# A change to a kernel

A Trainium2 kernel in raw Bass. Each change is traced through the code before it is run; then its result is given, and at the end why.

## The inputs

From the reference program:

~~~python
D_MODEL = 1024
BATCH = 1
SEQ = 256
DEPTH = 2
HEAD_DIM = 64
ROPE_THETA = 500000.0
ROPE_FRAC = 4
EPS = 1e-6
Q_BLOCK = 128
A_WIDTH = D_MODEL // 2
A_GROUPS = 4
A_GDIM = A_WIDTH // A_GROUPS
A_CHUNK = 128
B_HEADS = 8
B_QK_DIM = 32
B_V_DIM = 2 * B_QK_DIM
B_WIDTH = B_HEADS * B_V_DIM
C_WIDTH = D_MODEL // 2
C_KERNEL = 31
D_HEADS = 8
D_KV_GROUPS = 2
D_WIDTH = D_HEADS * HEAD_DIM
CMP_BLOCK = 32
CMP_STRIDE = 16
CMP_HIDDEN = 2 * HEAD_DIM
SLC_BLOCK = 64
SLC_TOPK = 16
WINDOW = 512
MEM_TOKENS = 256
M_HEADS = 4
M_WIDTH = M_HEADS * HEAD_DIM
MIX_WIDTH = A_WIDTH + B_WIDTH + M_WIDTH
EVEN_SPLITS = (A_WIDTH, A_WIDTH, A_WIDTH,
               2 * B_HEADS * B_QK_DIM, 2 * B_HEADS * B_QK_DIM, B_WIDTH, B_WIDTH,
               M_WIDTH, M_WIDTH)
ODD_SPLITS = (C_WIDTH, C_WIDTH, C_WIDTH,
              D_WIDTH, 6 * D_KV_GROUPS * HEAD_DIM, 3 * D_HEADS, D_WIDTH,
              M_WIDTH, M_WIDTH)
EVEN_IN = sum(EVEN_SPLITS)
ODD_IN = sum(ODD_SPLITS)
D_RNN = D_MODEL
def setup_inputs(seed=0):
    out = dict(first_inputs(seed))
    for name, value in second_inputs(seed + 1).items():
        if name != "x":
            out[name + "_2"] = value
    return out
def setup_inputs(seed=0):
    import zlib
    import numpy as np
    out = dict(_drawn_inputs(seed))
    spreads = {}
    factors = {'mem_norm': 7.841,
     'l0_a_vnorm': 4.243,
     'l0_b_qnorm': 2.963,
     'l0_b_knorm': 2.703,
     'l0_b_lk1': 2.986,
     'l0_b_lq2': 8.0,
     'l0_b_subln': 3.196,
     'l0_m_qnorm': 8.0,
     'l0_m_knorm': 8.0,
     'l1_c_conv_b': 3.689,
     'l1_c_norm': 3.106,
     'l1_d_qnorm': 7.143,
     'l1_d_knorm': 7.319,
     'l1_d_cmp_pos_k': 8.0,
     'l1_d_cmp_pos_v': 8.0,
     'l1_m_qnorm': 8.0,
     'l1_m_knorm': 8.0,
     'norm_mix_g_2': 2.896,
     'norm_ffn_g_2': 3.319,
     'lru_ba_2': 8.0,
     'lru_bx_2': 5.959,
     'kv_ada_b_2': 6.417,
     'kv_norm_g_2': 8.0,
     'mla_kv_latent_g_2': 8.0,
     'mla_q_latent_g_2': 8.0,
     'final_g_2': 2.812}
    for name, (base, spread) in spreads.items():
        noise = np.random.default_rng([zlib.crc32(name.encode()), seed]).standard_normal(out[name].shape)
        drawn = base * np.exp(spread * noise) if base else spread * noise
        out[name] = __import__('jax').numpy.asarray(drawn.astype(out[name].dtype))
    for name, factor in factors.items():
        out[name] = (out[name] * factor).astype(out[name].dtype)
    return out
~~~

## The kernel

This version passes the check below. Parts that the changes do not touch are left out, as marked.

~~~python
import math
from contextlib import ExitStack
import numpy as np
import concourse.bass as bass
from concourse import mybir
F32 = mybir.dt.float32
F32R = mybir.dt.float32r
I32 = mybir.dt.int32
U32 = mybir.dt.uint32
ALU = mybir.AluOpType
ACT = mybir.ActivationFunctionType
AX = mybir.AxisListType
P = 128
S = 256
NT = S // P
D = 1024
KD = D // P
# ... lines 18 to 20 left out
B_HEADS, B_DK, B_DV = 8, 32, 64
M_HEADS, HD = 4, 64
D_HEADS, D_GROUPS = 8, 2
A_GROUPS = 4
C_KERNEL, C_BLOCKS = 31, 4
CMP_BLOCK, CMP_STRIDE = 32, 16
N_CMP = (S - CMP_BLOCK) // CMP_STRIDE + 1
MIX = 1280
KMIX = MIX // P
LAM_INIT = 0.8 - 0.6 * math.exp(-0.3)
ROPE_THETA, ROPE_THETA_2 = 500000.0, 10000.0
EVEN_IN, ODD_IN = 4096, 3864
# ... lines 33 to 36 left out
PEER_HEADS, N_KEYS, TOPK = 8, 128, 16
SLOTS = PEER_HEADS * TOPK
TWO_PI = 2.0 * math.pi
EVEN_RANGES = [(0, 1024, "gelu_tanh"), (1024, 1536, "silu"), (1536, 3072, "copy"), (3072, 3584, "silu"),
# ... lines 41 to 62 left out
        self.own, self.counts, self.eng = own, counts, None
    def on(self, eng):
        self.eng = eng
        return self
    def __call__(self, ins, sem=None, wait=True):
        sem = self.own if sem is None else sem
# ... lines 69 to 74 left out
def build(nc, I, out, upto=99):
    ctx = ExitStack()
    counts = {}
    lasting = lambda name: ctx.enter_context(nc.semaphore(name))
    of_stage, cleared = [], []
    def sem(name):
        of_stage.append(nc.alloc_semaphore(name))
        return of_stage[-1]
# ... lines 83 to 97 left out
    at = [BASE]
# ... lines 99 to 107 left out
    GM = place("gain_mod", [P, 5, KD])
    ident = place("ident", [P, P])
# ... lines 110 to 116 left out
    at[0] = AUX
# ... lines 118 to 120 left out
    HT = place("h_t", [P, KD, S])
# ... lines 122 to 124 left out
    PANELS = at[0]
# ... lines 126 to 130 left out
    def C(name, i=0, n=1):
        return COLS[:, col[name] + i:col[name] + i + n]
    SLOT = KMIX * 512 * 4
    WORK = max(PANELS + 2 * SLOT, RINGS + 53248)
    WORK_END = WORK + N_KEYS * S * 4
    assert WORK_END <= TOP, (WORK_END, TOP)
    slots = [nc.alloc_sbuf_tensor_at(f"panel{i}", [P, SLOT // 4], F32, offset=o)
             for i, o in enumerate((PANELS, PANELS + SLOT, WORK_END - SLOT))]
# ... lines 139 to 150 left out
    zone = Zone()
    bank_pair = nc.alloc_psum_tensor("bank_pair", [P, 2, 512], F32)
    banks = [bank_pair[:, i, :] for i in range(2)] + [nc.alloc_psum_tensor(f"bank{i}", [P, 512], F32) for i in range(2, 8)]
# ... lines 154 to 156 left out
    acc_ready = lasting("acc_ready")
# ... lines 158 to 174 left out
    ODD_PANELS = ((0, 512), (512, 512), (1536, 512), (2048, 512), (2560, 512), (3352, 512), (3072, 280), (1024, 512))
# ... lines 176 to 220 left out
    def wait_panel(pe, i):
        pe.wait_ge(loaded[i % 3], dma_value[i])
    owners = []
    def acc_bank(g):
        return banks[g % 4]
    def wait_acc_free(pe, g):
        if g >= 4:
            o = owners[g - 4]
            pe.wait_ge(acc_free[o], owners[:g - 3].count(o))
# ... lines 230 to 240 left out
        for _ in range(n):
# ... lines 242 to 256 left out
        def load(self, sp, steps):
            while self.loads < min((self.steps_planned + steps) // 2 + 3, self.total // 2):
                q = self.loads
                if q >= 3:
                    sp.wait_ge(mod_used, q - 2)
                sp.dma_start(mod_ring[:, q % 3, :], mod_tiles[q]).then_inc(mod_loaded[q % 3], 16)
                self.loads += 1
            self.steps_planned += steps
        def add(self, f, dve, steps):
            for _ in range(min(steps, self.total - self.steps)):
                q = self.steps // 2
                if self.steps % 2:
                    dve.wait_ge(mod_loaded[q % 3], 16 * (q // 3) + 16)
                    w = mod_ring[:, q % 3, :]
                    f(nc.vector.scalar_tensor_tensor(w, w, 1.0, CROW[:, :], ALU.mult, ALU.mult,
                                                     accum_out=MOD[:, q:q + 1]), mod_used)
                self.steps += 1
    modulation = Modulation()
    def project(name, lhs, evac, owner, K=KD, width=None, chunks=None, ahead=3, mod_steps=0,
                beside=None, norm_next=False):
        if not stage():
            return
        ps = pn[name]
# ... lines 280 to 285 left out
        owners.extend(owner(i, t) for i, _, _, _, t in todo)
        m0 = modulation.steps
        plan = mod_steps if type(mod_steps) is list else [mod_steps] * len(todo)
        before = lambda j: m0 + sum(plan[:max(j, 0)])
# ... lines 290 to 324 left out
    def project_split(name, src, evac, owner, K=KD, parts=None, mod_steps=0, norm_next=False):
# ... lines 326 to 329 left out
        ps = pn[name]
# ... lines 331 to 335 left out
        src_high, src_low, w_high, w_low, used = (
            sem(f"split{n}_{x}") for x in ("src_high", "src_low", "w_high", "w_low", "used"))
# ... lines 338 to 416 left out
        zone.at = mark
    def project_rows(name, rows, order, evac, normed_at, gains=None, gated=False, ready=None, at_act=None, at_dve=None,
# ... lines 419 to 424 left out
        ps = pn[name]
# ... lines 426 to 436 left out
        turned, src_high, src_low, w_high, w_low, used = (
            sem(f"rows{n}_{x}") for x in ("turned", "src_high", "src_low", "w_high", "w_low", "used"))
# ... lines 439 to 462 left out
        with StageBlock() as block:
# ... lines 464 to 470 left out
            def _(pe):
                def turn(m):
                    if m - 4 >= plain:
                        pe.wait_ge(src_low, m - 3 - plain)
                    elif m >= 4:
                        pe.wait_ge(src_high, m - 3)
                    if m in ready:
                        pe.wait_ge(*ready[m])
                    for t in range(NT):
                        last = nc.tensor.transpose(banks[4 + m % 4][:, t * P:(t + 1) * P], rows(order[m], t), ident[:, :])
                    last.then_inc(turned, 1)
                for m in range(3):
                    turn(m)
                for q, (i, m) in enumerate(slices):
# ... lines 485 to 494 left out
                    else:
# ... lines 496 to 501 left out
                        high, low = ring[:, n % 4, 0, :], ring[:, n % 4, 1, :]
# ... lines 503 to 574 left out
        zone.at = mark
        return xn
    def project_t(name, w_of, groups, ks, rhs, evac, owner, ahead=3, mod_steps=0):
        if not stage():
            return
        ps = pn[name]
# ... lines 581 to 622 left out
    def inverse_root(f, v, y, t, mean_done, root_done, eng, done=None):
# ... lines 624 to 641 left out
    def turned_rows(xn, jobs):
        n = Stage.count
        tr_done, turned_act, turned_dve = (sem(f"norm{n}_{x}") for x in ("transposed", "turned_act", "turned_dve"))
        def on_act(act):
            for k in range(1, KD, 2):
                act.wait_ge(tr_done, k + 1)
                got = banks[4 + k % 4][:, 0:S]
                for d, mult, add in jobs:
                    if add is None:
                        ins = nc.scalar.activation(d[:, k, :], got, ACT.Copy, scale=mult[:, k:k + 1])
                    else:
                        ins = nc.scalar.activation(d[:, k, :], got, ACT.Identity, scale=mult[:, k:k + 1], bias=add[:, k:k + 1])
                    ins.then_inc(turned_act, 1)
        def on_dve(dve):
            for k in range(0, KD, 2):
                dve.wait_ge(tr_done, k + 1)
                got = banks[4 + k % 4][:, 0:S]
                for d, mult, add in jobs:
                    if add is None:
                        ins = nc.vector.tensor_scalar(d[:, k, :], got, mult[:, k:k + 1], None, ALU.mult)
                    else:
                        ins = nc.vector.tensor_scalar(d[:, k, :], got, mult[:, k:k + 1], add[:, k:k + 1], ALU.mult, ALU.add)
                    ins.then_inc(turned_dve, 1)
        def there(eng, k):
            eng.wait_ge(turned_act if k % 2 else turned_dve, len(jobs) * (k // 2 + 1))
        def turn(pe, k):
            if k >= 4:
                there(pe, k - 4)
            for t in range(NT):
                last = nc.tensor.transpose(banks[4 + k % 4][:, t * P:(t + 1) * P], xn[:, t, k * P:(k + 1) * P], ident[:, :])
            last.then_inc(tr_done, 1)
        def ahead(pe, k):
            if k == 0:
                for m in range(3):
                    turn(pe, m)
            there(pe, k)
        def behind(pe, k):
            if k + 3 < KD:
                turn(pe, k + 3)
        return on_act, on_dve, there, ahead, behind
# ... lines 682 to 739 left out
        at, c = [], 0
        for src, _, _, _ in todo:
# ... lines 742 to 791 left out
    def ropes(f, eng, todo, half, tmp):
        before = None
        room = tmp.shape[1] // 2
        used = [0, 0]
# ... lines 796 to 817 left out
    def attention(steps, score_banks=(0, 1, 6, 7), beside=None):
# ... lines 819 to 838 left out
        with StageBlock() as block:
            @block.tensor
            def _(pe):
                for s in range(N + VALUE):
# ... lines 843 to 866 left out
                    if s >= VALUE:
# ... lines 868 to 871 left out
                        for x in range(rows(w)):
                            tiles = w["nk"][x] // P
# ... lines 874 to 916 left out
                    f(nc.vector.tensor_tensor_reduce(out, got, mask, scale=-w["scale"], scalar=3.0e38, op0=ALU.add, op1=ALU.min,
                                                     accum_out=neg_max[:, u % 16:u % 16 + 1]), maxed, wait=False)
# ... lines 919 to 966 left out
        zone.at = mark
# ... lines 968 to 1024 left out
    def first_block():
# ... lines 1026 to 1030 left out
        ps = pn["mkv"]
# ... lines 1032 to 1035 left out
        src_high, src_low, w_high, w_low, used = (sem(f"first_{x}") for x in ("src_high", "src_low", "w_high", "w_low", "used"))
# ... lines 1037 to 1048 left out
        with StageBlock() as block:
# ... lines 1050 to 1067 left out
            def _(pe):
                def turn(who, lo, hi):
                    _, _, done, _, _ = jobs[who]
                    if lo == 0:
                        pe.wait_ge(ident_ready, 1)
                        pe.wait_ge(done["normed_dve"], 1)
                        pe.wait_ge(done["normed_act"], 1)
                    for k in range(lo, hi):
                        if k >= 4:
                            pe.wait_ge(done["copied_act" if k % 2 else "copied_dve"], k // 2 - 1)
                        elif who == "x":
                            pe.wait_ge(of_mem["copied_act" if k % 2 else "copied_dve"], KD // 2)
                        for t in range(NT):
                            last = nc.tensor.transpose(banks[4 + k % 4][:, t * P:(t + 1) * P], xn[:, t, k * P:(k + 1) * P],
                                                       ident[:, :])
                        last.then_inc(done["turned"], 1)
                turn("mem", 0, 4)
                for q in range(2 * KD):
# ... lines 1086 to 1089 left out
                    high, low = ring[:, q % 4, 0, :], ring[:, q % 4, 1, :]
# ... lines 1091 to 1106 left out
            def _(act):
# ... lines 1108 to 1119 left out
                def scale(who):
# ... lines 1121 to 1168 left out
            def _(dve):
# ... lines 1170 to 1180 left out
                def scale(who):
# ... lines 1182 to 1244 left out
    def ranges_evac(dst, ranges, width):
        def evac(f, who, i, t, bank, free):
            c0 = i * 512
            n = min(512, width - c0)
            parts = [(max(a, c0), min(b, c0 + n), fn) for a, b, fn in ranges if max(a, c0) < min(b, c0 + n)]
            for j, (a, b, fn) in enumerate(parts):
                last = j == len(parts) - 1
                if who == "v":
                    ins = nc.vector.tensor_copy(dst[:, t, a:b], bank[:, a - c0:b - c0])
                else:
                    ins = nc.scalar.activation(dst[:, t, a:b], bank[:, a - c0:b - c0], FUNCS[fn])
                f(ins, free if last else None, wait=False)
# ... lines 1257 to 1271 left out
    def add_to_x(gate=None):
        def evac(f, who, i, t, bank, free, x_done=None):
            xs = X[:, t, i * 512:(i + 1) * 512]
            if gate is None:
                f(nc.vector.tensor_tensor(xs, bank[:, :], xs, ALU.add), free)
            else:
                tmp = gate[1][:, 0:512]
                f(nc.vector.tensor_tensor(tmp, bank[:, :], gate[0][:, i * 512:(i + 1) * 512], ALU.mult), free)
                f(nc.vector.tensor_tensor(xs, tmp, xs, ALU.add), x_done)
        return evac
    MIX_ORDER = (0, 1, 2, 3, 8, 9, 4, 5, 6, 7)
    zone.at = behind_rows
# ... lines 1284 to 1301 left out
    MQT = lambda h, t: P0[:, t, 2048 + h * P:2048 + (h + 1) * P]
# ... lines 1303 to 1307 left out
    def even_input():
# ... lines 1309 to 1311 left out
        ps = pn["even_in"]
# ... lines 1313 to 1316 left out
        src_high, src_low, w_high, w_low, used = (sem(f"even_{x}") for x in ("src_high", "src_low", "w_high", "w_low", "used"))
# ... lines 1318 to 1344 left out
        def wait_used(eng, q):
# ... lines 1346 to 1348 left out
            else:
                eng.wait_ge(used, i * (KD - 1) + k + 1)
        at = {}
        def dve_work(f, dve):
# ... lines 1353 to 1380 left out
            f(v.tensor_tensor(lam[:, 2:3], lam[:, 1:2], lam[:, 0:1], ALU.subtract), wait=False)
# ... lines 1382 to 1385 left out
            for b, batch in enumerate(batches):
# ... lines 1387 to 1425 left out
                if b == 0:
                    for e in batch:
# ... lines 1428 to 1437 left out
                        f(v.tensor_tensor(x1, tmp[0], tmp[1], ALU.subtract), normed[0], wait=False)
# ... lines 1439 to 1453 left out
        with StageBlock() as block:
# ... lines 1455 to 1462 left out
            def _(dve):
# ... lines 1464 to 1467 left out
                for q, (i, k) in enumerate(slices):
                    if i == 0:
                        dve.wait_ge(src_high, k + 1)
                        nc.vector.tensor_tensor(HTL[:, k, :], HT[:, k, :], HTH[:, k, :].bitcast(F32), ALU.subtract)\
                            .then_inc(src_low, 1)
# ... lines 1473 to 1476 left out
                    if q:
                        dve.wait_ge(w_high, q)
                        w = slots[ps[i] % 3][:, k * 512:(k + 1) * 512]
                        nc.vector.tensor_tensor(ring[:, q % 4, 1, :], w, ring[:, q % 4, 0, :].bitcast(F32), ALU.subtract)\
                            .then_inc(w_low, 1)
# ... lines 1482 to 1506 left out
            def _(pe):
                def turn(name):
                    if name == "normed2":
                        pe.wait_ge(mem_normed, 1)
                        for l in range(2):
                            for b in range(2):
                                for t in range(NT):
                                    c = (2 * b + t) * P
                                    last = nc.tensor.transpose(banks[4 + l][:, c:c + P],
                                                               P0[:, t, MEM_K + 256 * l + b * P:MEM_K + 256 * l + (b + 1) * P],
                                                               ident[:, :])
                            last.then_inc(mem_turned, 1)
                    if name == "normed0":
                        pe.wait_ge(mem_copied, 2)
                        pe.wait_ge(normed[0], 4 * NT)
                        for i, a in enumerate((1536, 2048)):
                            for t in range(NT):
                                for b in range(4):
                                    last = nc.tensor.transpose(banks[4 + 2 * i + t][:, b * P:(b + 1) * P],
                                                               P0[:, t, a + b * P:a + (b + 1) * P], ident[:, :])
                                last.then_inc(qk_turned, 1)
                    if name == "normed1":
                        pe.wait_ge(normed[1], 2 * NT)
                        pe.wait_ge(qk_copied, 2)
                        for t in range(NT):
                            for b in range(2):
                                last = nc.tensor.transpose(banks[4][:, (2 * t + b) * P:(2 * t + b + 1) * P],
                                                           P0[:, t, 3584 + b * P:3584 + (b + 1) * P], ident[:, :])
                        last.then_inc(mq_turned, 1)
                        pe.wait_ge(masked, 1)
                        pe.wait_ge(qk_copied, 4)
                        for t in range(NT):
                            for g in range(A_GROUPS):
                                last = nc.tensor.matmul(banks[5 + t][:, g * P:(g + 1) * P], wst[:, g, :],
                                                        P0[:, t, 512 + g * P:512 + (g + 1) * P], start=True, stop=True)
                            last.then_inc(z_done, 1)
                for q, (i, k) in enumerate(slices):
# ... lines 1544 to 1548 left out
                    if q == 0:
# ... lines 1550 to 1553 left out
                        last.then_inc(used, 1)
                        continue
                    if i == 0:
                        pe.wait_ge(src_low, k + 1)
                    pe.wait_ge(w_low, q)
                    high, low = ring[:, q % 4, 0, :], ring[:, q % 4, 1, :]
                    for t in range(NT):
# ... lines 1561 to 1564 left out
                        if k == KD - 1:
                            last.then_inc(acc_ready, 1)
                    if k < KD - 1:
                        last.then_inc(used, 1)
# ... lines 1569 to 1571 left out
            def _(act):
                f = act_f.on(act)
                evac = ranges_evac(P0, EVEN_RANGES, EVEN_IN)
                def evacuate(i):
                    for t in range(NT):
                        act.wait_ge(acc_ready, g0 + 2 * i + t + 1)
# ... lines 1578 to 1593 left out
                def copy_mem():
                    for l in range(2):
                        act.wait_ge(mem_turned, l + 1)
                        nc.scalar.activation(MKT[:, l, :, :].rearrange("p b s -> p (b s)"), banks[4 + l][:, :], ACT.Copy,
                                             scale=C("mem_k_gain", l)).then_inc(mem_copied, 1)
# ... lines 1599 to 1623 left out
                for q, (i, k) in enumerate(slices):
# ... lines 1625 to 1639 left out
                    if i == 0:
                        nc.scalar.activation(HTH[:, k, :], HT[:, k, :], ACT.Copy).then_inc(src_high, 1)
# ... lines 1642 to 1645 left out
                    if q:
                        w = slots[ps[i] % 3][:, k * 512:(k + 1) * 512]
                        nc.scalar.activation(ring[:, q % 4, 0, :], w, ACT.Copy).then_inc(w_high, 1)
# ... lines 1649 to 1677 left out
        zone.at = mark
    even_input()
    steps = []
    for h in range(B_HEADS):
        for t in range(NT):
            nk = (t + 1) * P
            steps.append(dict(qT=[QT[:, 2 * h + m, t * P:(t + 1) * P] for m in range(2)],
                              kT=[KT((2 * h + m) // 4, t + 1) for m in range(2)], nk=[nk, nk],
                              v=[[P0[:, k, 2560 + h * B_DV:2560 + (h + 1) * B_DV] for k in range(t + 1)]] * 2,
                              scale=B_DK ** -0.5, mask=causal[:, S - nk:S], lam=lam[:, 2:3], coef=None,
# ... lines 1688 to 1719 left out
        zone.at = subln_end
# ... lines 1721 to 1724 left out
    odd_rows = even_output()
    zone.at = keep_first
# ... lines 1727 to 1729 left out
    odd_mix_end = zone.at
# ... lines 1731 to 1743 left out
    def conv_tile(name, shape):
        nonlocal conv_room
        t = nc.alloc_sbuf_tensor_at(name, shape, F32, offset=conv_room)
# ... lines 1747 to 1749 left out
    CT = conv_tile("conv_in_t", [P, C_BLOCKS, PAD + S])
    CY = conv_tile("conv_out_t", [P, C_BLOCKS, S])
# ... lines 1752 to 1757 stand in the diff
    HID = zone("cmp_hidden", [P, 2, D_GROUPS, N_CMP])
    HIDV = zone("cmp_hidden_heads", [P, D_HEADS, CMP_STRIDE])
# ... lines 1760 to 1763 left out
    PC = zone("cmp_probs", [P, NT, D_HEADS, CMP_STRIDE])
# ... lines 1765 to 1777 stand in the diff
            return
        ps, pc = pn["odd_in"], pn["cmp"][0]
        gc = first_group[pc]
        owners.extend("a" * 2 * (len(ps) + 1))
        group = lambda j: first_group[ps[j // 2]] + j % 2
        evacuated = lambda j: owners[:group(j) + 1].count("a")
        hidden_done = owners[:gc + 2].count("a")
        (cleared_d, glu_done, glu_turned, conv_in, raw_doubled, raw_turned, raw_copied, operand_ready, hid_spread, k_cmp_done,
         k_cmp_copied, v_cmp_done, v_cmp_stored, q_turned, q_copied, k_turned, k_copied, m_turned, k_cmp_turned, conv_done,
         conv_turned) = (
            sem(f"odd_{x}") for x in (
                "cleared", "glu_done", "glu_turned", "conv_in", "raw_doubled", "raw_turned", "raw_copied", "operand_ready",
                "hidden_spread", "k_cmp_done", "k_cmp_copied", "v_cmp_done", "v_cmp_stored", "q_turned", "q_copied", "k_turned",
# ... lines 1791 to 1797 stand in the diff
        COLS0, COLS1, M_COL, C_COL = slice(0, 24), slice(24, 34), 24, 32
        with StageBlock() as block:
# ... lines 1800 to 1807 stand in the diff
            def _(pe):
                def beside(j):
                    if j == 4:
                        for t in range(NT):
                            pe.wait_ge(glu_done, 1)
                            for b in range(C_BLOCKS):
                                last = nc.tensor.transpose(banks[6 + t][:, b * P:(b + 1) * P], P1[:, t, b * P:(b + 1) * P],
                                                           ident[:, :])
                            last.then_inc(glu_turned, 1)
                    if j == 8:
                        pe.wait_ge(raw_doubled, 2 * NT)
                        for i in range(2):
                            for g in range(D_GROUPS):
                                for t in range(NT):
                                    c = (2 * g + t) * P
                                    last = nc.tensor.transpose(banks[4 + i][:, c:c + P],
                                                               RAW2[:, t, i, g].rearrange("p a d -> p (a d)"), ident[:, :])
                            last.then_inc(raw_turned, 1)
                    if j == 11:
# ... lines 1827 to 1829 left out
                        for i in range(2):
# ... lines 1831 to 1835 left out
                            last.then_inc(acc_ready, 1)
# ... lines 1837 to 1860 left out
                    if j == 15:
                        pe.wait_ge(normed[1], 3)
                        pe.wait_ge(v_cmp_stored, 1)
                        for t in range(NT):
                            for b in range(2):
                                c = (2 * b + t) * P
                                last = nc.tensor.transpose(banks[5][:, c:c + P], P1[:, t, M_Q + b * P:M_Q + (b + 1) * P],
                                                           ident[:, :])
                        last.then_inc(m_turned, 1)
                        pe.wait_ge(k_copied, 1)
                        nc.tensor.transpose(banks[4][:, 0:N_CMP], KC[:, :, :].rearrange("p g d -> p (g d)"),
                                            ident[0:N_CMP, 0:N_CMP]).then_inc(k_cmp_turned, 1)
                        pe.wait_ge(conv_done, 1)
                        pe.wait_ge(q_copied, NT)
                        for t in range(NT):
                            for b in range(C_BLOCKS):
# ... lines 1877 to 1896 stand in the diff
            def _(act):
                f = act_f.on(act)
                def evac(*js):
                    for j in js:
                        n0, n = ODD_PANELS[j // 2]
                        t, bank = j % 2, acc_bank(group(j))
                        act.wait_ge(acc_ready, group(j) + 1)
                        parts = [(max(a, n0), min(b, n0 + n), fn) for a, b, fn in ODD_RANGES if max(a, n0) < min(b, n0 + n)]
                        for a, b, fn in parts:
                            last = nc.scalar.activation(P1[:, t, a:b], bank[:, a - n0:b - n0], FUNCS[fn])
                            if b == n0 + n:
                                last.then_inc(acc_free["a"], 1)
# ... lines 1909 to 1912 left out
                    nc.scalar.activation(room[:, o:o + 2 * w].rearrange("p (t w) -> p t w", t=NT), flat(a, w), ACT.Square)\
                        .then_inc(squared[b], 1)
# ... lines 1915 to 1928 stand in the diff
                for t in range(NT):
                    for i in range(2):
# ... lines 1931 to 1934 left out
                evac(8)
# ... lines 1936 to 1939 left out
                evac(9)
                squares(0, K_WIN, P, 1280, 9)
                evac(10)
                root(0, COLS0)
                evac(11)
                squares(1, M_Q, 256, 0, 11)
                for i in range(2):
                    act.wait_ge(acc_ready, gc + i + 1)
# ... lines 1948 to 1953 left out
                evac(12)
# ... lines 1955 to 1958 left out
                nc.scalar.activation(room[0:N_CMP, 512:512 + P], KC[:, :, :].rearrange("p g d -> p (g d)"), ACT.Square)\
                    .then_inc(squared[1], 1)
# ... lines 1961 to 1966 stand in the diff
                        r = slice(HD * j, HD * j + HD)
                        last = nc.scalar.activation(DQT[r, j::2, t * P:(t + 1) * P],
# ... lines 1969 to 1972 left out
                evac(15)
                act.wait_ge(m_turned, 1)
                for j in range(2):
                    r = slice(HD * j, HD * j + HD)
                    nc.scalar.activation(MQT[r, j::2, :], banks[5][r, :].rearrange("p (b s) -> p b s", b=2), ACT.Copy)
# ... lines 1978 to 1980 left out
            def _(dve):
# ... lines 1982 to 1985 left out
                def conv(lo, hi):
                    for k in range(lo, hi):
                        ready()
                        for b in range(C_BLOCKS):
                            w = C("l1_c_conv_w", C_BLOCKS * k + b)
                            if k == 0:
                                ins = v.tensor_scalar(CY[:, b, :], CT[:, b, 0:S], w, C("l1_c_conv_b", b), ALU.mult, ALU.add)
# ... lines 1993 to 2004 left out
                    ready()
                    f(v.tensor_tensor(y, y, u, ALU.mult), wait=False)
# ... lines 2007 to 2018 stand in the diff
                    for odd in range(2):
                        r = slice(HD * odd, HD * odd + HD)
                        steps = RT[r, i, :, :].rearrange("p g (m j) -> p j g m", j=CMP_STRIDE)
                        for late in range(2):
                            ks = slice(late * CMP_K // 2, (late + 1) * CMP_K // 2)
                            f(v.tensor_tensor(OP[r, i, ks, :, :], steps[:, odd::2, :, late:late + N_CMP],
                                              POST[r, i, ks].unsqueeze(2).unsqueeze(3)
# ... lines 2026 to 2031 stand in the diff
                    f(v.tensor_reduce(ss[:, 0, c:c + G], room[:, o:o + 2 * w].rearrange("p (g d) -> p g d", d=HD), AX.X, ALU.add),
# ... lines 2033 to 2060 left out
                for x1, x2, tmp in turns:
                    f(v.tensor_tensor(x1, tmp[0], tmp[1], ALU.subtract), normed[0], wait=False)
# ... lines 2063 to 2091 left out
                f(v.tensor_tensor(x1, tmp[0], tmp[1], ALU.subtract), normed[1], wait=False)
# ... lines 2093 to 2098 left out
            def _(pool):
                f = pool_f.on(pool)
                f(nc.gpsimd.memset(CT[:, :, 0:PAD], 0.0))
                f(nc.gpsimd.memset(ss[:, 0, COLS1], 1.0))
# ... lines 2103 to 2115 stand in the diff
    for h in range(D_HEADS):
        g = h // (D_HEADS // D_GROUPS)
        for j, v0 in enumerate((2432, 2688)):
            steps.append(dict(qT=[dq(h)[:, t * P:(t + 1) * P] for t in range(NT)], kT=[KDT[:, j, 0:(t + 1) * P] for t in range(NT)],
                              v=[[P1[:, k, v0 + g * HD:v0 + (g + 1) * HD] for k in range(t + 1)] for t in range(NT)],
                              nk=[(t + 1) * P for t in range(NT)], scale=HD ** -0.5,
# ... lines 2122 to 2149 left out
    def cmp_att_act(f, act, i):
        if i == 1:
            for t in range(NT):
                act.wait_ge(cmp_shifted, t + 1)
                f(nc.scalar.activation(PC[:, t, :, 0:N_CMP], PC[:, t, :, 0:N_CMP], ACT.Exp), cmp_exped, wait=False)
# ... lines 2155 to 2199 left out
    def gain_work(jobs, a, b):
        def work(f):
            f(nc.vector.tensor_tensor(MOD[:, a:b], MOD[:, a:b], C("ada_b_2", a, b - a), ALU.add))
            for i, scale, gain in jobs:
                f(nc.vector.scalar_tensor_tensor(GM[:, i, :], scale, 1.0, gain, ALU.add, ALU.mult), wait=False)
# ... lines 2205 to 2238 left out
        zone.at = odd_mix_end
# ... lines 2240 to 2245 left out
    zone.at = WORK
# ... lines 2247 to 2274 left out
        zone.at = mark
# ... lines 2276 to 2290 left out
    def lru_block():
# ... lines 2292 to 2297 left out
        at = {job: g0 + n for n, job in enumerate(order)}
# ... lines 2299 to 2310 left out
        turned_act, turned_dve, _, turn_ahead, turn_behind = turned_rows(lru_rows, [(HT, GM[:, 0, :], sh1)])
        with StageBlock() as block:
# ... lines 2313 to 2329 left out
            def _(pe):
                def wide_group(g, w, cols):
# ... lines 2332 to 2341 left out
                    last.then_inc(acc_ready, 1)
                for job in order:
# ... lines 2344 to 2349 left out
                    else:
# ... lines 2351 to 2359 left out
                        last.then_inc(acc_ready, 1)
# ... lines 2361 to 2366 left out
                for n, half in enumerate(halves):
                    for i in range(2):
                        w = slots[outs[i] % 3][:, 0:KD * 512].rearrange("p (k n) -> p k n", k=KD)
                        for t in range(NT):
# ... lines 2371 to 2378 left out
                            if n:
                                last.then_inc(acc_ready, 1)
                keep_streaming(banks[7], 8)
            @block.scalar
            def _(act):
# ... lines 2384 to 2386 left out
                def gelu(n):
                    g = at[("gel", n)]
                    act.wait_ge(acc_ready, g + 1)
                    freed(nc.scalar.activation(GT[:, 2 * n:2 * n + 2, :].rearrange("p a b -> p (a b)"), acc_bank(g)[:, :], ACT.Gelu))
                def sigmoids(n):
                    for kind, dst, name in (("r", R, "lru_ba_2"), ("i", IG, "lru_bx_2")):
                        g = at[(kind, n)]
                        act.wait_ge(acc_ready, g + 1)
# ... lines 2395 to 2403 left out
                def root(n):
                    act.wait_ge(m_ready, n + 1)
                    nc.scalar.activation(TH[:, halves[n], :], TH[:, halves[n], :], ACT.Sqrt, scale=-1.0).then_inc(root_ready, 1)
# ... lines 2407 to 2409 left out
                for n in range(4):
                    g = at[("rec", n)]
                    act.wait_ge(acc_ready, g + 1)
# ... lines 2413 to 2532 left out
    def peer(l, q_name, rows_in, jobs_in, gate_cols, normed_at=None, gains=None):
        zone.at = WORK
        zone.limit = WORK_END - SLOT
# ... lines 2536 to 2565 left out
        if stage():
# ... lines 2567 to 2570 left out
            scored, sc_ready, keys_done, decode_in, decoded, exp_in, exp_out, high = (
# ... lines 2572 to 2575 left out
            turned_act, turned_dve, turned_there, turn_ahead, turn_behind = turned_rows(rows_in, jobs_in)
# ... lines 2577 to 2982 left out
        if stage():
# ... lines 2984 to 2986 left out
            ut_high, ut_low, acted, summed, gelued, w_full, w_high, weighted, applied = (
# ... lines 2988 to 3032 left out
            with StageBlock() as block:
# ... lines 3034 to 3082 left out
                def _(pe):
# ... lines 3084 to 3093 left out
                    def apply(b, k, final, opens=False):
                        pe.wait_ge(v_low, b + 1)
                        pe.wait_ge(weighted, b + 1)
                        high, low = weights_at(b)
# ... lines 3098 to 3205 left out
                def _(dve):
# ... lines 3207 to 3225 left out
                    def weigh(b, s):
# ... lines 3227 to 3231 left out
                        high, low = weights_at(b)
# ... lines 3233 to 3289 left out
        zone.at = WORK
        return XN
    zone.at = WORK
    HKV = zone("h_kv_t", [P, KD, S])
    latent_start = zone.at
    next_sh1, next_sc1, _, _, next_sc2, _ = mods(48)
    def latent_gains(f):
        f(nc.vector.tensor_tensor(MOD[:, 48:112], MOD[:, 48:112], C("ada_b_2", 48, 64), ALU.add))
        for i, scale, gain in ((2, next_sc1, C("norm_mix_g_2", 8, 8)), (3, next_sc2, C("norm_ffn_g_2", 8, 8)),
                               (4, MOD[:, 104:112], C("kv_norm_g_2", 0, 8))):
# ... lines 3300 to 3303 left out
    zone.at = latent_start
# ... lines 3305 to 3329 left out
    def latent_input():
# ... lines 3331 to 3341 left out
        turned_act, turned_dve, _, turn_ahead, turn_behind = turned_rows(
# ... lines 3343 to 3566 left out
        zone.at = WORK
# ... lines 3568 to 3608 left out
    tiles = (len(rows) + P - 1) // P
# ... lines 3610 to 3646 left out
~~~

## The check

Each version is built for the chip and then run in the instruction-level simulator with its race detector on. The run must end, and the outputs must be finite and agree with the reference within bounds. A version can fail by a data race, a semaphore race, a deadlock, NaN or inf, wrong values, a read of memory that it has not written, or a refusal by the build. The simulator fills memory that was never written with NaN and refuses most reads of bytes that still belong to an earlier tile. The race detector takes semaphore waits and drains, with what follows from them, as order. Queue order serves between TensorE's matmuls and transposes, except in the row-tile case below; on another engine it does not order a compute instruction's write after an earlier compute instruction's read, whatever the distance. It also counts as data races, when nothing orders them, two engines on one PSUM bank and 32-partition quadrant, reads included; two matmuls from different row tiles of one tiling mode into one bank and quadrant; and two Pool instructions in which different Q7 cores both read or both write the same 16 partitions, the cores being counted from each operand's start partition. A wait on an engine's compute instruction covers its earlier compute instructions. Most reads of SBUF or PSUM bytes last written under another tensor's name are refused, padding included.

## Change 1, to the kernel above

~~~diff
--- before.py
+++ after.py
@@ -1752,6 +1752,8 @@
     CN = conv_tile("conv_out", [P, NT, 512])
     cgain = conv_tile("c_norm", [P, 512])
     load_early.append((cgain[:, :], bcast(I["l1_c_norm"])))
+    SRC_HIGH = nc.alloc_sbuf_tensor_at("odd_src_high", [P, KD, S], F32R, offset=zone.at)
+    SRC_LOW = nc.alloc_sbuf_tensor_at("odd_src_low", [P, KD, S], F32R, offset=odd_mix_end - NT * MIX * 4)
     DQT = zone("d_q_t", [P, D_HEADS, S])
     KDT = zone("d_k_t", [P, 2, S])
     MQT = zone("m_q_t", [P, M_HEADS, S])
@@ -1765,13 +1767,18 @@
     PCT = zone("cmp_probs_t", [P, NT, P])
     cst = zone("cmp_stats", [P, 2, NT, D_HEADS])
     cmp_mark = zone.at
+    HIGH_RING = [nc.alloc_sbuf_tensor_at(f"odd_w_high{i}", [P, 512], F32R, offset=zone.at + i * 2048) for i in range(2)]
     RT = zone("cmp_raw_t", [P, 2, D_GROUPS, S])
     OPN = D_GROUPS * N_CMP
     OPS = zone("cmp_operand", [P, 2 * CMP_K * OPN + P - OPN])
     OP = OPS[:, 0:2 * CMP_K * OPN].rearrange("p (i k g n) -> p i k g n", i=2, k=CMP_K, g=D_GROUPS)
+    HIGH_RING += [nc.alloc_sbuf_tensor_at(f"odd_w_high{i + 2}", [P, 512], F32R, offset=zone.at + i * 2048) for i in range(2)]
     RAW2 = zone("cmp_raw_twice", [P, NT, 2, D_GROUPS, 2, HD])
     room = zone("square_room", [P, 1536])
     K_SLC, K_WIN, M_Q = 2304, 2560, 3352
+    SPLIT = 3
+    LOW_SLOTS = [nc.alloc_sbuf_tensor_at(f"odd_w_low{i}", [P, SLOT // 4], F32R, offset=o)
+                 for i, o in enumerate((PANELS, PANELS + SLOT, WORK_END - SLOT))]
     dq = lambda h: DQT[:, 2 * (h % 4) + h // 4, :]
     def odd_input():
         if not stage():
@@ -1791,7 +1798,19 @@
                 "k_copied", "m_turned", "k_cmp_turned", "conv_done", "conv_turned"))
         squared, mean_done, root_done, normed = (
             [sem(f"odd_{x}{b}") for b in range(2)] for x in ("squared", "means", "roots", "normed"))
-        turned_act, turned_dve, _, turn_ahead, turn_behind = turned_rows(odd_rows, [(HT, C("l1_norm", 0, 8), None)])
+        rows_turned, plain_act, plain_dve, src_high, src_low, w_high, w_low, used = (
+            sem(f"odd_{x}") for x in ("rows_turned", "src_plain_act", "src_plain_dve", "src_high", "src_low", "w_high", "w_low",
+                                      "w_used"))
+        norm_gain = lambda k: C("l1_norm", k)
+        turned_bank = lambda k: banks[4 + k % 4][:, 0:S]
+        slice_in = lambda tiles, i, k: tiles[ps[i] % 3][:, k * 512:(k + 1) * 512]
+        high_of = lambda i, k: HIGH_RING[(i * KD + k) % 4][:, :]
+        def wait_high_used(eng, q):
+            i, k = divmod(q, KD)
+            if k == KD - 1:
+                eng.wait_ge(acc_ready, group(2 * i + 1) + 1)
+            else:
+                eng.wait_ge(used, i * (KD - 1) + k + 1)
         flat = lambda a, w: P1[:, :, a:a + w]
         heads = lambda a, w: P1[:, :, a:a + w].rearrange("p t (g d) -> p t g d", d=HD)
         rows_of = [(1536, 512, dg[:, 0, :], 0, 0), (K_SLC, P, dg[:, 1, :], 1024, 16), (K_WIN, P, dg[:, 1, :], 1280, 20)]
@@ -1800,8 +1819,9 @@
             @block.sync
             def _(sp):
                 issue_early(sp)
-                modulation.load(sp, 28)
+                tiles_ahead = {ps[0]: 6, ps[1]: 8, ps[3]: 4, ps[4]: 10}
                 for p in range(ps[0], ps[-1] + 1):
+                    modulation.load(sp, tiles_ahead.get(p, 0))
                     load_panels(sp, p + 3)
             v0 = small[0]
             @block.tensor
@@ -1877,20 +1897,48 @@
                                 last = nc.tensor.transpose(banks[6 + t][:, b * P:(b + 1) * P], CY[:, b, t * P:(t + 1) * P],
                                                            ident[:, :])
                             last.then_inc(conv_turned, 1)
-                for i, p in enumerate(ps):
-                    n = ODD_PANELS[i][1]
+                def turn(k):
+                    if k >= 4:
+                        pe.wait_ge(src_low, k - 3)
+                        pe.wait_ge(plain_act if k % 2 else plain_dve, (k - 4) // 2 + 1)
+                    for t in range(NT):
+                        last = nc.tensor.transpose(banks[4 + k % 4][:, t * P:(t + 1) * P], odd_rows[:, t, k * P:(k + 1) * P],
+                                                   ident[:, :])
+                    last.then_inc(rows_turned, 1)
+                for k in range(3):
+                    turn(k)
+                for i in range(SPLIT):
+                    wait_acc_free(pe, group(2 * i))
+                    wait_acc_free(pe, group(2 * i + 1))
+                    for k in range(KD):
+                        if i == 0:
+                            pe.wait_ge(src_low, k + 1)
+                        pe.wait_ge(w_low, i * KD + k + 1)
+                        high, low = high_of(i, k), slice_in(LOW_SLOTS, i, k)
+                        for t in range(NT):
+                            for x, (lhs, w) in enumerate(((SRC_HIGH, high), (SRC_HIGH, low), (SRC_LOW, high))):
+                                last = nc.tensor.matmul(acc_bank(group(2 * i + t))[:, :], lhs[:, k, t * P:(t + 1) * P], w,
+                                                        start=(k == 0 and x == 0), stop=(k == KD - 1 and x == 2))
+                            if k == KD - 1:
+                                last.then_inc(acc_ready, 1)
+                        if k < KD - 1:
+                            last.then_inc(used, 1)
+                        if i == 0 and k + 3 < KD:
+                            turn(k + 3)
+                        if i == 2 and k == 2:
+                            beside(4)
+                pe.wait_ge(plain_act, KD // 2)
+                pe.wait_ge(plain_dve, KD // 2)
+                for i in range(SPLIT, len(ps)):
+                    p, n = ps[i], ODD_PANELS[i][1]
                     w = slots[p % 3][:, 0:KD * n].rearrange("p (k n) -> p k n", k=KD)
                     wait_panel(pe, p)
                     for t in range(NT):
                         j = 2 * i + t
                         wait_acc_free(pe, group(j))
                         for k in range(KD):
-                            if j == 0:
-                                turn_ahead(pe, k)
                             last = nc.tensor.matmul(acc_bank(group(j))[:, 0:n], HT[:, k, t * P:(t + 1) * P], w[:, k, :],
                                                     start=(k == 0), stop=(k == KD - 1))
-                            if j == 0:
-                                turn_behind(pe, k)
                         last.then_inc(acc_ready, 1)
                         beside(j)
             @block.scalar
@@ -1915,14 +1963,33 @@
                 def root(b, cols):
                     act.wait_ge(mean_done[b], 1)
                     nc.scalar.activation(ss[:, 1, cols], ss[:, 0, cols], ACT.Sqrt).then_inc(root_done[b], 1)
-                turned_act(act)
-                evac(0, 1, 2, 3, 4)
+                def round_w(i, lo, hi):
+                    for k in range(lo, hi):
+                        q = i * KD + k
+                        if k == 0:
+                            wait_panel(act, ps[i])
+                        if q >= 4:
+                            wait_high_used(act, q - 4)
+                        nc.scalar.activation(high_of(i, k), slice_in(slots, i, k), ACT.Copy).then_inc(w_high, 1)
+                for k in range(KD):
+                    act.wait_ge(rows_turned, k + 1)
+                    nc.scalar.activation(SRC_HIGH[:, k, :], turned_bank(k), ACT.Copy, scale=norm_gain(k)).then_inc(src_high, 1)
+                    round_w(0, k, k + 1)
+                    if k % 2:
+                        nc.scalar.activation(HT[:, k, :], turned_bank(k), ACT.Copy, scale=norm_gain(k)).then_inc(plain_act, 1)
+                round_w(1, 0, 4)
+                evac(0, 1)
+                round_w(1, 4, KD)
+                round_w(2, 0, 4)
+                evac(2, 3)
+                round_w(2, 4, KD - 1)
                 act.wait_ge(cleared_d, 1)
                 for t in range(NT):
                     act.wait_ge(glu_turned, t + 1)
                     nc.scalar.activation(CT[:, :, PAD + t * P:PAD + (t + 1) * P],
                                          banks[6 + t][:, :].rearrange("p (b c) -> p b c", b=C_BLOCKS), ACT.Copy).then_inc(conv_in, 1)
-                evac(5)
+                round_w(2, KD - 1, KD)
+                evac(4, 5)
                 squares(0, 1536, 512, 0, 5)
                 evac(6, 7)
                 act.wait_ge(acc_free["a"], evacuated(7))
@@ -1961,6 +2028,7 @@
                 evac(13)
                 root(1, COLS1)
                 evac(14)
+                act.wait_ge(cleared_d, 2)
                 for t in range(NT):
                     act.wait_ge(q_turned, t + 1)
                     for j in range(2):
@@ -2007,12 +2075,37 @@
                 def means(cols, n, done):
                     ready()
                     f(v.tensor_scalar(ss[:, 0, cols], ss[:, 0, cols], 1.0 / n, EPS, ALU.mult, ALU.add), done, wait=False)
-                turned_dve(dve)
-                modulation.add(f, dve, 28)
+                def lower_w(i, k):
+                    if k == 0:
+                        wait_panel(dve, ps[i])
+                    dve.wait_ge(w_high, i * KD + k + 1)
+                    v.tensor_tensor(slice_in(LOW_SLOTS, i, k), slice_in(slots, i, k), high_of(i, k).bitcast(F32), ALU.subtract)\
+                        .then_inc(w_low, 1)
+                for k in range(KD):
+                    if k % 2 == 0:
+                        dve.wait_ge(rows_turned, k + 1)
+                        v.tensor_scalar(HT[:, k, :], turned_bank(k), norm_gain(k), None, ALU.mult).then_inc(plain_dve, 1)
+                    dve.wait_ge(src_high, k + 1)
+                    v.scalar_tensor_tensor(SRC_LOW[:, k, :], turned_bank(k), norm_gain(k), SRC_HIGH[:, k, :].bitcast(F32),
+                                           ALU.mult, ALU.subtract).then_inc(src_low, 1)
+                    lower_w(0, k)
+                    if k in (3, 6):
+                        modulation.add(f, dve, 2)
+                for k in range(KD):
+                    lower_w(1, k)
+                    if k < 5:
+                        modulation.add(f, dve, 2)
+                for k in range(4):
+                    lower_w(2, k)
                 dve.wait_ge(acc_free["a"], evacuated(3))
                 v.tensor_tensor(flat(0, 512), flat(0, 512), flat(512, 512), ALU.mult).then_inc(glu_done, 1)
+                for k in range(4, KD):
+                    lower_w(2, k)
+                    if k == 5:
+                        modulation.add(f, dve, 2)
                 dve.wait_ge(conv_in, NT)
                 conv(0, 14)
+                modulation.add(f, dve, 8)
                 for i in range(2):
                     dve.wait_ge(raw_copied, i + 1)
                     dve.wait_ge(small_loaded, v0)
@@ -2026,6 +2119,7 @@
                                               .broadcast_to([HD, CMP_K // 2, D_GROUPS, N_CMP]), ALU.add),
                               operand_ready, wait=False)
                 conv(14, 17)
+                modulation.add(f, dve, 4)
                 dve.wait_ge(squared[0], 3)
                 for a, w, _, o, c in rows_of:
                     G = 2 * w // HD
@@ -2103,13 +2197,15 @@
                 f(nc.gpsimd.memset(HIDV[:, :, :], 0.0))
                 f(nc.gpsimd.memset(KCT[:, :], 0.0))
                 f(nc.gpsimd.memset(OPS[:, 2 * CMP_K * OPN:], 0.0))
-                for T in (DQT[:, :, :], MQT[:, :, :], PC[:, :, :, :]):
+                for T in (MQT[:, :, :], PC[:, :, :, :]):
                     f(nc.gpsimd.memset(T, 0.0))
                 f(nc.gpsimd.memset(own_rows[:, :], 1.0))
                 f(nc.gpsimd.affine_select(out=own_rows[:, :], in_=own_rows[:, :], compare_op=ALU.is_ge, fill=0.0, base=0,
                                           pattern=[[-CMP_STRIDE, D_HEADS]], channel_multiplier=1))
                 f(nc.gpsimd.affine_select(out=own_rows[:, :], in_=own_rows[:, :], compare_op=ALU.is_ge, fill=0.0,
                                           base=CMP_STRIDE - 1, pattern=[[CMP_STRIDE, D_HEADS]], channel_multiplier=-1), cleared_d)
+                pool.wait_ge(acc_ready, group(2 * SPLIT - 1) + 1)
+                f(nc.gpsimd.memset(DQT[:, :, :], 0.0), cleared_d)
     odd_input()
     zone.at = cmp_mark
     steps = memory_steps(1, lambda h, t: MQT[:, h, t * P:(t + 1) * P], mix[:, :, 1024:1280])
~~~

### Trace

1. The hunks in order.
 - New aliases: SRC_HIGH (8 KiB per partition at `zone.at`, the later DQT address), SRC_LOW (8 KiB at `odd_mix_end - NT*MIX*4`, 10,240 bytes of the mix rows), HIGH_RING 0-1 at `cmp_mark` (over RT), HIGH_RING 2-3 over RAW2, and LOW_SLOTS over the three panel slots.
 - Semaphores: eight replace those of `turned_rows`; helpers `high_of` and `wait_high_used` are added.
 - SP: modulation loads of 6, 8, 4 and 10 steps by panel, sum 28.
 - PE: `turn`, split groups for panels 0-2 with `beside(4)` at i=2, k=2, then plain panels 3-7.
 - ACT: source rounding, `round_w`, evacuations interleaved; later `act.wait_ge(cleared_d, 2)`.
 - DVE: HT even blocks, SRC_LOW, `lower_w`, modulation in pieces.
 - Pool: the DQT memset moves behind `acc_ready`.

2. Shapes. SRC_HIGH is [P, 8, 256] fp32 = 8,192 bytes; DQT [P, 8, 256] is 8,192 bytes. They coincide if the zone adds no padding. SRC_LOW takes the first 8,192 of 10,240 bytes. RT is 2*2*256*4 = 4,096 bytes, the two 2,048-byte ring slots. RAW2 is 2*2*2*2*64*4 = 4,096 bytes, the other two. Exact cover in both places.

3. Does SRC_HIGH's last read precede the DQT memset? Pool waits `acc_ready, group(5) + 1`; `acc_ready` rises by one per group, so that value marks the last split matmul (i=2, t=1, k=7, x=2). PE completions go in program order. DVE's reads of SRC_HIGH finished before `src_low` 8, on which PE waited. DQT is ordered after them.

4. Who waits on `cleared_d`? Formerly one increment. Now the first f(...,cleared_d) gives 1 and the DQT memset 2. ACT waits 1 before writing CT, then 2 before the DQT writes. Could count 1 come from the later one? Both are Pool instructions, and the second increment follows a Pool wait in program order. The Q7 cores can overlap instructions, but f waits by default (`wait=True`), so the first has completed before the second begins. Any other `cleared_d` waits in left-out lines would concern level 1 and are unseen.
 Does Pool's wait form a cycle? ACT needs cleared 1 for CT; Pool issues that before its `acc_ready` wait. No cycle.

5. PSUM banks during the source turn. `turn(k)` writes banks 4+k%4. For k=4 it waits `src_low` 1 and `plain_dve` 1 (k-4=0 is even). `src_low` 1 implies `src_high` 1, so ACT has read bank 4, and DVE has read it twice. For k=5: `src_low` 2, and `plain_act` (1//2)+1 = 1. ACT issues the k=1 plain copy after round_w(0,1). Good. k=7: `plain_act` 2, good.
 Do ACT and DVE read one bank at once? For even k, DVE waits `rows_turned` k+1 and starts `tensor_scalar` on `turned_bank(k)`, while ACT, on the same wait, starts the SRC_HIGH activation on `turned_bank(k)`. Both read bank 4+k%4 on all four quadrants at the same time. The check counts two engines on one bank and quadrant, reads included, as a data race. Is there an order between them at k=0? ACT: `act.wait_ge(rows_turned, 1)`, then the activation. DVE: `dve.wait_ge(rows_turned, 1)`, then `tensor_scalar`, and only afterwards `dve.wait_ge(src_high, 1)`. Nothing orders ACT's read against the DVE `tensor_scalar`: ACT does not wait on `plain_dve`, and DVE's wait on `src_high` comes after it. So the pair is unordered.

6. The odd case: at k=1 DVE waits `src_high` 2 and reads bank 5 for SRC_LOW. ACT's sequence is SRC_HIGH(1), round_w(0,1), then the plain HT copy from bank 5, with no wait on `src_low`. DVE's `scalar_tensor_tensor` of bank 5 and ACT's HT activation of bank 5 are again unordered. In the removed code each k was read by one engine only (`turned_act` odd, `turned_dve` even), so this sharing is new. The Trainium skill's PSUM page says that ScalarE and VectorE reads of one bank and quadrant collide even as read against read, and give wrong data.

7. Could a zone or bank layout separate them? `turned_bank = lambda k: banks[4 + k % 4][:, 0:S]` is the same bank, all 128 partitions, in both engines. No quadrant separation exists. Could hidden lines 1800-1985 add waits? The two loops are fully printed, and hidden prologue lines before DVE's `conv` cannot order the k=0 pair through `src_high`, which is new in this diff and not used there.

8. Ring reuse. `wait_high_used(act, q-4)` at q=4 gives i=0, k=0: used ≥ 1. At q=11: divmod(7, 8) = (0, 7), so acc_ready ≥ group(1)+1. At q=12: (1, 0), used ≥ 8; `used` counts 7 per panel, so 8 is panel 1's k=0. Correct. DVE also read the ring; PE waited `w_low` of that slice, so DVE's read is behind it.

9. LOW_SLOTS in-place write: DVE writes the low half over the raw slice after ACT's read (`w_high` q+1). PE reads it after `w_low`. The loader's refill of slot p%3 waits in unseen `load_panels`; panels 3-5 then read `slots` names written afresh by DMA.

10. Deadlock walk at `beside(4)`. PE at i=2, k=2 waits `glu_done`; DVE needs `acc_free` for evacuated(3), ACT does evac(2,3) after round_w(2,0,4). At q=19 that needs (1, 7): group(3)'s `acc_ready`, reached before i=2. PE's accumulators for i=2 are groups 4 and 5 relative, needing the bank release of evac(0,1), done before round_w(1,4,8). ACT's round_w(2,4,7) needs used of q=16..18: k=2's `used` precedes `beside(4)`. DVE's lower_w(2,4) follows `glu_done`. ACT then waits for `glu_turned`, which PE issues. It closes.

11. Banks 6 and 7 in `beside(4)`: the source reads ended before `w_low`/`src_low` 8 for DVE. ACT's HT copy of k=7 from bank 7 precedes round_w(1,·) on ACT, and `w_low` of panel 1 follows it through `w_high`. Ordered.

12. Modulation steps: DVE adds 2·2 + 5·2 + 2 + 8 + 4 = 28, matching 28 loaded. By panel 1 SP has allowed 14; DVE consumes 14 in the first two loops. No starvation shows.

13. Weighing. Deadlock, counts and aliases trace clean where printed. The shared reads of banks 4-7 by ScalarE and VectorE are unordered on every pass of the source loop, beginning with k=0, where both engines are released by the same `rows_turned` increment. The race detector should report this at the first turned block, before any value can be compared. Expected failure: a data race through a PSUM bank conflict.

Verdict before the run: it fails with a data race (chance of passing: 4 in 100).

### Result

The version failed with a data race.

~~~text
PsumBankConflict: PSUM bank conflict (core 0): Activation READ(bank4) and the earlier DVE READ(bank4) both use PSUM bank 4, partitions 0-31, and nothing orders them: the earlier instruction is DVE instruction #418 and engine Activation is only synchronized with DVE instructions through #417.
Prior Instruction I-3492 : DVE TensorScalarPtr wait:S[odd_rows_turned]>=1 out=[dt.float32@h_t_60_set:[[2048, 128], [1, 256]]] in=[dt.float32@bank4_set:[[512, 128], [1, 256]], dt.float32@cols_49_set+16:[[384, 128], [1, 1]]] op0=AluOpType.mult reverse0=False op1=AluOpType.bypass reverse1=False apply_transpose=False is_tensor_scalar_addr=False is_scalar_tensor_tensor=False is_tensor_tensor_scan=False negate_second_output=False  update:S[odd_src_plain_dve]++1
Current Instruction I-3333 : ACT Activation wait:S[odd_rows_turned]>=1 out=[dt.float32r@odd_src_high_2847_set:[[2048, 128], [1, 256]]] in=[dt.float32@bank4_set:[[512, 128], [1, 256]], 0, dt.float32@cols_49_set+16:[[384, 128], [1, 1]], 0] func=ActivationFunctionType.Copy  update:S[odd_src_high]++1
~~~

## Trying a fix

Step 5 found it: DVE #418 is the k=0 `tensor_scalar`, and the Activation's SRC_HIGH read of bank4 is synchronized only through #417; both wait `odd_rows_turned` >= 1. Step 6 names the odd-block twin. All ACT reads of a block must precede DVE's, with `src_high` between.

~~~diff
--- before.py
+++ after.py
@@ -1974,8 +1974,8 @@
                 for k in range(KD):
                     act.wait_ge(rows_turned, k + 1)
+                    if k % 2:
+                        nc.scalar.activation(HT[:, k, :], turned_bank(k), ACT.Copy, scale=norm_gain(k)).then_inc(plain_act, 1)
                     nc.scalar.activation(SRC_HIGH[:, k, :], turned_bank(k), ACT.Copy, scale=norm_gain(k)).then_inc(src_high, 1)
                     round_w(0, k, k + 1)
-                    if k % 2:
-                        nc.scalar.activation(HT[:, k, :], turned_bank(k), ACT.Copy, scale=norm_gain(k)).then_inc(plain_act, 1)
                 round_w(1, 0, 4)
                 evac(0, 1)
@@ -2084,5 +2084,5 @@
                 for k in range(KD):
                     if k % 2 == 0:
-                        dve.wait_ge(rows_turned, k + 1)
+                        dve.wait_ge(src_high, k + 1)
                         v.tensor_scalar(HT[:, k, :], turned_bank(k), norm_gain(k), None, ALU.mult).then_inc(plain_dve, 1)
                     dve.wait_ge(src_high, k + 1)
~~~

For even k, DVE's plain read now waits for ACT's only read. For odd k, ACT's plain copy precedes the SRC_HIGH copy, so `src_high` k+1 covers both reads before SRC_LOW. No count changes, and ACT gains no wait, so no cycle arises. The bank's next transpose still waits `src_low`. The risk left is a second fault in the aliases over the mix rows, RT or RAW2, whose earlier users are partly left out. Chance of passing: 80 in 100.

The patched version passed the check.

The run confirms that both kinds of shared read are now ordered; neither hunk was tested alone, and the version was not run on a chip. The patch cures the fault and keeps the split. It gives up the overlap of the paired reads and puts odd-k rounding behind the HT copy. "All ACT reads of a block must precede DVE's" is too strong: for odd k, ACT could instead wait for `src_low` k+1 before its HT copy.

## Why change 1 failed

The deciding rule is that two engines may not use one PSUM bank and quadrant unordered, reads included. It is in the check and in the Trainium skill's PSUM page. A common wait for the TensorE write does not satisfy it. Before the change, `turned_rows` gave each block to one engine.

A chip would be harmed where the reads overlap (not run): by that page, colliding ScalarE and VectorE reads raise an error and mostly return wrong data.

The trace in hindsight. The trace's forecast was right. Step 5 decided it, and step 6 found the odd-k pair, which no message names and which the patched version orders too. The recounts hold: 4,096 bytes for RT and RAW2, `used` 8 at q = 12, and 28 modulation steps. Step 4 rested on the left-out body of `f`, step 9 on the left-out `load_panels`, and step 12 on the left-out starting counts of `Modulation`, whose `load` and `add` are printed. The result settles the doubt of step 7 about hidden ordering. The pass of the patched version settles, for the checker only, the doubts about aliases, refills and deadlock.

To carry over. When a change makes a second engine use a PSUM bank and quadrant, check that the two engines' accesses there, reads included, are ordered against each other, in either direction; a shared wait on the TensorE write does not order two readers.
